# A change to a kernel

A Trainium2 kernel in raw Bass. Each change is traced through the code before it is run; then its result is given, and at the end why.

## The inputs

From the reference program:

~~~python
D_MODEL = 2048
BATCH = 1
SEQ = 256
DEPTH = 1
A_HEADS = 8
A_HEAD_DIM = 128
A_WIDTH = A_HEADS * A_HEAD_DIM
MOBA_BLOCK = 256
MOBA_TOPK = 3
MOBA_QBLOCK = 64
R_HEADS = 4
R_QK_DIM = 256
R_V_DIM = 512
R_QK_WIDTH = R_HEADS * R_QK_DIM
R_V_WIDTH = R_HEADS * R_V_DIM
R_CHUNK = 256
_FF_RAW = -(-8 * D_MODEL // 3)
D_FF = -(-_FF_RAW // 256) * 256
EPS = 1e-6
SEQ_ALIGN = 256
GLA_HEADS = 4
GLA_DK = 128
GLA_DV = 256
GLA_RANK = 16
GLA_TAU = 16.0
GLA_CHUNK = 64
DIFF_HEADS = 4
DIFF_DQK = 128
DIFF_DV = 2 * DIFF_DQK
Q_BLOCK = 128
D_FF_2 = 5632
CONV_W = 3
GLA_QK = GLA_HEADS * GLA_DK
GLA_V = GLA_HEADS * GLA_DV
DIFF_QK = DIFF_HEADS * 2 * DIFF_DQK
DIFF_V = DIFF_HEADS * DIFF_DV
MIX_WIDTH = GLA_V + DIFF_V
IN_SPLITS = (GLA_QK, GLA_QK, GLA_V, GLA_V, GLA_RANK, DIFF_QK, DIFF_QK, DIFF_V)
IN_COLS = sum(IN_SPLITS)
_drawn_inputs = setup_inputs
def setup_inputs(seed=0):
    out = dict(first_inputs(seed))
    for name, value in second_inputs(seed + 1).items():
        if name != "x":
            out[name + "_2"] = value
    return out
def setup_inputs(seed=0):
    import zlib
    import numpy as np
    out = dict(_drawn_inputs(seed))
    spreads = {}
    factors = {'q_norm': 8.0, 'k_norm': 8.0, 'b_alpha_2': 3.052, 'lambda_q1_2': 8.0, 'conv_b_2': 5.383}
    for name, (base, spread) in spreads.items():
        noise = np.random.default_rng([zlib.crc32(name.encode()), seed]).standard_normal(out[name].shape)
        drawn = base * np.exp(spread * noise) if base else spread * noise
        out[name] = __import__('jax').numpy.asarray(drawn.astype(out[name].dtype))
    for name, factor in factors.items():
        out[name] = (out[name] * factor).astype(out[name].dtype)
    return out
~~~

## The kernel

This version passes the check below. Parts that the changes do not touch are left out, as marked.

~~~python
from contextlib import ExitStack
import numpy as np
import concourse.bass as bass
from concourse import mybir
F32 = mybir.dt.float32
F32R = mybir.dt.float32r
ALU = mybir.AluOpType
ACT = mybir.ActivationFunctionType
AX = mybir.AxisListType
P = 128
SEQ = 256
NT = SEQ // P
DM = 2048
KT = DM // P
EPS = 1e-6
CHUNK = 1024
CPB = 8
SLOTS = 4
# ... lines 19 to 21 left out
A_HEADS = 8
LATE = (0, 3, 4, 6)
TURNED_SCALE = (0, 3, 4, 6)
HOSTED = 4
POOL_TILES = ((0, 0), (1, 0), (0, 1))
NORM_AT = (2, 5, 9, 13)
# ... lines 28 to 37 left out
KEPT = 3 * P
GAIN = {"mix": 0, "ffn": 16, "pre2": 32, "ffn2": 48, "q": 64, "k": 65, "lq1": 66, "lk1": 67, "lq2": 68, "lk2": 69}
GAIN_ROWS = 70
# ... lines 41 to 43 left out
    ident = np.eye(P)
# ... lines 45 to 64 left out
    first = np.concatenate([ident, ones, dist], 1)
# ... lines 66 to 69 left out
        self.eng, self.sem, self.base, self.k, self.at = eng, sem, 0, 0, None
# ... lines 71 to 79 left out
        self.base, self.k, self.at = self.base + self.k, 0, None
# ... lines 81 to 85 left out
        self.base, self.k, self.at = self.base + n * self.k, 0, None
def two_blocks(nc, a, out, c_first, c_decay, c_second):
    with ExitStack() as ctx:
# ... lines 89 to 91 left out
        def S(name):
            if name not in sems:
                sems[name] = ctx.enter_context(nc.semaphore(name))
            return sems[name]
        raw = sb("raw", [P, SLOTS, CHUNK])
        whi = sb("whi", [P, SLOTS, CHUNK], F32R)
        wlo = sb("wlo", [P, SLOTS, CHUNK], F32R)
        hT = sb("hT", [P, KT, 2, SEQ], F32R)
        big = sb("big", [P, 48 * SEQ])
        area_d = sb("area_d", [P, NT * DM])
# ... lines 102 to 104 left out
        temp = sb("temp", [P, 2048])
        first = sb("first", [P, 2 * P + KEPT])
        masks = sb("masks", [P, 9 * P + LW])
        gains = sb("gains", [P, GAIN_ROWS])
        conv = sb("conv", [P, CONV_ROWS])
        small = sb("small", [P, 96])
        ident, ones = first[:, 0:P], first[:, P:2 * P]
# ... lines 112 to 115 left out
        tiles_a = area[0].rearrange("p (n t) -> p n t", t=SEQ)
# ... lines 117 to 125 left out
        va = area_g[:, :].rearrange("p (t n) -> p t n", t=NT)
        head_sq, head_root = area_d[:, 1024:1536], area_d[:, 1536:2048]
# ... lines 128 to 134 left out
        oaT = split_e[:, :, :].rearrange("p (h s) t -> p h s t", s=2)
# ... lines 136 to 141 left out
        ps = ctx.enter_context(nc.psum_tensor("ps", [P, 8, 512], F32))
        def halves(x):
            return x.rearrange("p (b a) -> p b a", b=2) if len(x.shape) == 2 else x.rearrange("p n (b a) -> p n b a", b=2)
        def in_turn(x):
            return x.rearrange("p (b a) -> p a b", b=2) if len(x.shape) == 2 else x.rearrange("p n (b a) -> p n a b", b=2)
# ... lines 147 to 161 left out
        recip = keep("recip", 2)
# ... lines 163 to 182 left out
        base, n_blocks = {}, 0
# ... lines 184 to 188 left out
        hi_ready, lo_ready, split_used = S("hi_ready"), S("lo_ready"), S("split_used")
        acc_freed = S("acc_freed")
# ... lines 191 to 208 left out
        def _(sp):
# ... lines 210 to 239 left out
            sp.dma_start(first[:, 0:P], c_first[:, 0:P]).then_inc(S("ident_in"), 16)
# ... lines 241 to 250 left out
            sp.dma_start(first[:, P:2 * P], c_first[:, P:2 * P]).then_inc(S("ones_in"), 16)
# ... lines 252 to 282 left out
        def _(pe):
            def nothing(c):
                pass
            def acc_free(blk, all_of_them=False):
                if isinstance(blk, int) and blk == 0:
                    return
                pe.wait_ge(acc_freed, blk + 1 if all_of_them else blk)
            def chunk_ready(blk, c, turned, upto):
# ... lines 291 to 301 stand in the diff
                        for ft in range(tiles):
                            acc = ps[:, 4 * par + ft, :]
                            f = slice(k2 * 512 + ft * P, k2 * 512 + ft * P + P)
                            if kt == 0 and bank_free is not None:
                                bank_free(ft)
                            pe.matmul(acc, whi[:, c % SLOTS, f], in_turn(hT[:, kt, :, :]), start=(kt == 0), stop=False)
                            mm = pe.matmul(acc[:, 0:SEQ], wlo[:, c % SLOTS, f], in_turn(hT[:, kt, 0, :]), start=False,
                                           stop=(kt == KT - 1))
                    mm.then_inc(split_used, 1)
                    side(c)
# ... lines 312 to 317 left out
            def rows_block(blk, par, turned=None, side=nothing, whole=False, x=lambda kt: hT[:, kt, :, :]):
                acc_free(blk, whole)
                side(-1)
                for c in range(CPB):
                    chunk_ready(blk, c, turned, c + 1)
                    for k2 in range(2):
                        kt = 2 * c + k2
                        for t in range(NT):
                            mm = rows_mm(ps[:, 2 * par + t, :], x(kt), t, c,
                                         slice(k2 * 512, k2 * 512 + 512), kt == 0, kt == KT - 1)
                    mm.then_inc(split_used, 1)
                    side(c)
            def tall_block(blk, bank, x, side=nothing, turned=None, turned0=0, free=None, whole=True, part=None):
# ... lines 331 to 333 left out
                for c in range(CPB if part is None else CPB - 2):
                    chunk_ready(blk, c, turned, turned0 + c // 2 + 1)
                    for hc in range(2):
                        if free is not None and c == 0:
                            free(hc)
                        for t in range(NT):
                            mm = rows_mm(ps[:, bank + 2 * hc + t, :], x(c), t, c,
                                         slice(hc * 512, hc * 512 + 512), c == 0, c == CPB - 1)
                    mm.then_inc(split_used, 1)
                    side(c)
                if part is not None:
                    chunk_ready(blk, CPB - 1, turned, turned0 + CPB // 2)
                    for hc in range(2):
                        for t in range(NT):
                            for c in (CPB - 2, CPB - 1):
                                mm = rows_mm(ps[:, bank + 2 * hc + t, :], x(c), t, c,
                                             slice(hc * 512, hc * 512 + 512), False, c == CPB - 1)
                                if hc == 1 and t == 1:
                                    mm.then_inc(split_used, 1)
                            if hc + t == 1:
                                mm.then_inc(part, 1)
                    side(CPB - 2)
                    side(CPB - 1)
            def pairs(name, n, form, side=None, first_side=None, turned=None, whole=True):
                b, start = base[name], 0
                if first_side is not None:
                    form(b, 0, turned=turned, side=first_side, whole=whole)
                    form(b + 1, 1)
                    start = 1
                if start < n // 2:
                    with pe.Fori(start, n // 2) as i:
                        for par in range(2):
                            form(b + 2 * i + par, par, side=(lambda c: side(c, 2 * i + par)) if side else nothing)
            def turn_group(u, src, j, bank, rows, evicted=0):
                if u == 0:
                    pe.wait_ge(x_in[j % 4], 16 * (j // 4 + 1))
                else:
                    pe.wait_ge(S(f"{'norm_in' if u in LATE else 'rows'}{u}"), rows)
                if evicted:
                    pe.wait_ge(S(f"turned{u}"), evicted)
                for k2 in range(2):
                    for t in range(NT):
                        mm = pe.transpose(ps[:, bank, k2 * SEQ + t * P:k2 * SEQ + t * P + P],
                                          src[:, t, (2 * j + k2) * P:(2 * j + k2 + 1) * P], ident)
                mm.then_inc(S(f"turn{u}"), 1)
            def turn_ahead(u, src, done=0):
                def side(c):
                    for j in ((0, 1) if c < 0 else (c + 2,)):
                        if done <= j < KT // 2:
                            turn_group(u, src, j, 4 + j % 4, j // 2 + (2 if u == 6 and j else 1), max(0, j - 3))
                    if u in TURNED_SCALE and c == CPB - 2:
                        pe.wait_ge(S("diag"), TURNED_SCALE.index(u) + 1)
                        pe.matmul(ps[:, 4, 0:SEQ], ones, scale_diag, start=True, stop=True).then_inc(S("scale"), 1)
                    if u in TURNED_SCALE and c == CPB - 1:
                        pe.wait_ge(S("scaled"), TURNED_SCALE.index(u) + 1)
                return side
            def blank(n, width):
                for _ in range(n):
                    pe.matmul(ps[:, 7, 0:width], temp[:, 0:P], temp[:, 0:width], start=True, stop=True)
            def turn_gains(lo, hi, bank):
                pe.transpose(ps[:, bank, 0:hi - lo], g_rows[0:hi - lo, 3 if lo else 0, :],
                             ident[0:hi - lo, 0:hi - lo]).then_inc(S("gain_t"), 1)
# ... lines 396 to 404 stand in the diff
                if c == CPB - 2:
                    pe.wait_ge(S("ones_in"), 16)
# ... lines 407 to 415 left out
            blank(1, 512)
            pe.wait_ge(S("ident_in"), 16)
# ... lines 418 to 430 stand in the diff
                pe.matmul(ps[:, bank, :], ones_r, sq_lo, start=False, stop=True).then_inc(S("a_ss"), 1)
            def head_norms(pos):
                if pos == 2:
                    pe.wait_ge(acc_freed, base["va"] + 1)
                if pos in NORM_AT:
                    head_sum(pos // 4, 4)
                if pos == 2:
                    pe.wait_ge(S("conv_in"), 48)
                    for n in range(2):
                        mm = pe.transpose(ps[:, 5 + n, 0:half_conv], g_rows[0:half_conv, 1 + n, :], ident[0:half_conv, 0:half_conv])
                    mm.then_inc(S("conv_t"), 1)
# ... lines 442 to 445 left out
            def attention(c, h):
                if c == 0:
                    pe.wait_ge(S("a_q"), h + 1)
                    for t in range(NT):
                        mm = pe.matmul(ps[:, 5, t * P:t * P + (t + 1) * P], qst[:, t * P:t * P + P],
# ... lines 451 to 474 stand in the diff
                    head_sum(h + HOSTED, 6)
            pairs("vr", 4, rows_block, side=attention_and_norm)
            pairs("ga", 4, rows_block, side=lambda c, i: attention(c, 4 + i))
            kst, aT = temp[:, 0:512], temp[:, 512:1024]
            def retention(c, h):
                if c == 0:
                    pe.wait_ge(S("r_k"), h + 1)
                    for jt in range(NT):
                        for d in range(2):
                            mm = pe.matmul(ps[:, 4, jt * SEQ:SEQ + jt * P], kst[:, d * SEQ + jt * P:d * SEQ + jt * P + P],
                                           tiles_b[:, bass.ds(2 * h + d, 1), jt * P:SEQ], start=(d == 0), stop=(d == 1))
                    mm.then_inc(S("r_score"), 1)
# ... lines 487 to 503 left out
            for n in range(4):
                def turn_merged(c):
                    if c == 0 and n == 1:
                        pe.wait_ge(acc_freed, base["or"] + 1)
# ... lines 508 to 518 left out
            for n in range(4):
                def out_side(c):
                    if n == 0:
                        turn_rest(c)
                    if n >= 2 and c == 1:
                        for j in (2 * n - 4, 2 * n - 3):
                            turn_group(3, resid, j, j, n - 1)
                rows_block(base["out"] + n, n, turned=None if n else S("turned2"), side=out_side, x=merged)
            def feed_out(name, u, last_side=nothing, part=None):
# ... lines 528 to 534 stand in the diff
                            pe.wait_ge(acc_freed, b + 1)
                        chunk_ready(blk, c, None, 0)
                        k = c % 4
                        for hc in range(2):
                            for t in range(NT):
                                mm = rows_mm(ps[:, 4 * (c // 4) + 2 * hc + t, :], staged[:, buf, k, :, :], t, c,
                                             slice(hc * 512, hc * 512 + 512), start and k == 0, stop and k == 3)
                        mm.then_inc(split_used, 1)
# ... lines 543 to 552 stand in the diff
                                        mm.then_inc(split_used, 1)
                                if hc + t < 2:
                                    mm.then_inc(part, 1)
# ... lines 556 to 572 left out
            pe.wait_ge(acc_freed, base["gv0"])
            for kt in range(KT):
                mm = pe.matmul(ps[:, 0, :], flat_e[:, kt * 64:kt * 64 + P], hT[:, kt, :, :], start=(kt == 0), stop=(kt == KT - 1))
            mm.then_inc(S("ga_mm"), 1)
            def low_rank(c):
                if c == 1:
                    pe.wait_ge(S("alpha_in"), 32)
                    pe.wait_ge(S("g_ga"), 1)
                    for t in range(NT):
                        mm = pe.matmul(ps[:, 6 + t, :], gaT[:, t * P:t * P + P], area_g[0:17, 0:512], start=True, stop=True)
                    mm.then_inc(S("g_z"), 1)
# ... lines 584 to 586 left out
            def linear_attention(c, h):
                bank, again = gla_bank(h), gla_again(h)
                if c in (0, again):
# ... lines 590 to 595 left out
                    elif h == 2:
                        pe.wait_ge(acc_freed, base["gg1"] + 1)
                    at = slice(t * 512 + h * P, t * 512 + h * P + P)
                    for la in (la_hi, la_lo):
                        for n in range(2):
                            cols = slice(n * 512 * (1 + t), n * 512 * (1 + t) + 512)
                            mm = pe.matmul(ps[:, sum_bank(h, t) + n, :], la[:, at], sums_r[:, cols], start=(la is la_hi), stop=(la is la_lo))
                    mm.then_inc(S("g_sum"), 1)
# ... lines 604 to 625 left out
                def side(c):
                    if c == 0 and h:
                        linear_out(h - 1)
                    linear_attention(c, h)
# ... lines 630 to 643 left out
            def diff_attention(pos):
                if pos == 0:
                    linear_out(G_HEADS - 1)
                if pos == 1:
                    pe.wait_ge(acc_freed, base["dv"] + 2)
                if 1 <= pos <= 4:
                    turn_group(5, rows_d, pos - 1, 4 + (pos - 1) % 2, pos, evicted=max(0, pos - 2))
                for h in at(pos, 7):
# ... lines 652 to 654 left out
                    for kt, t in ((0, 0), (0, 1), (1, 1)):
                        mm = pe.transpose(ps[:, 2, kt * SEQ + t * P:kt * SEQ + t * P + P],
                                          diff[:, (t + kt) * P:(t + kt + 1) * P], ident)
                    mm.then_inc(S("d_turn"), 1)
                for h in at(pos, 3):
                    for c in range(2):
                        for t in range(NT):
                            mm = pe.matmul(ps[:, c, t * P:t * P + (t + 1) * P], tiles_a[:, 2 * h + c, t * P:t * P + P],
                                           tiles_a[:, 8 + 2 * h + c, 0:(t + 1) * P], start=True, stop=True)
                    mm.then_inc(S("d_score"), 1)
# ... lines 665 to 674 left out
            def last_gla(c):
                if c == 1:
                    pe.wait_ge(acc_freed, base["dv"] + 1)
# ... lines 678 to 681 left out
            def last_kept(n):
                def wait(hc):
# ... lines 684 to 687 left out
                    for kept in ("m_kept0", "m_kept1"):
                        pe.wait_ge(S(kept), 2 * n - 1 + hc)
                return wait
            for n in range(4):
                tall_block(base["o2"] + n, 0 if n == 3 else 4, lambda c: hT[:, 8 * (n // 2) + c, :, :],
                           side=lambda c: diff_attention(8 * n + c + CPB) if c >= 0 else None,
                           turned=S("turned5") if n in (0, 2) else None, turned0=4 * (n // 2),
                           free=last_kept(n) if n < 3 else None, whole=False, part=S("o2_part"))
            def keep_warm(n):
                for _ in range(n):
                    pe.matmul(ps[:, 3, 0:SEQ], ident, first[:, 0:SEQ], start=True, stop=True)
# ... lines 699 to 708 stand in the diff
        def _(act):
            own = Chain(act, S("act_own"))
            def nothing(k):
                pass
            def split(blk, c):
                act.wait_ge(loaded[c % SLOTS], 16 * (2 * blk + c // SLOTS + 1))
                if not (isinstance(blk, int) and blk * CPB + c < SLOTS):
                    act.wait_ge(split_used, blk * CPB + c - SLOTS + 1)
                act.activation(whi[:, c % SLOTS, :], raw[:, c % SLOTS, :], ACT.Copy).then_inc(hi_ready, 1)
# ... lines 718 to 727 left out
            def block_done(blk):
                act.wait_ge(split_used, (blk + 1) * CPB)
            def low_sums(blk, par, lo=lo_sum):
                block_done(blk)
                act.wait_ge(acc_freed, blk + 1)
                act.activation(halves(lo.rearrange("p (f t) -> p f t", f=4)),
                               halves_of(ps[:, 4 * par:4 * par + 4, SEQ:]), ACT.Copy)\
                    .then_inc(lo_copied, 1)
            def pairs(name, n, epilogue, side=None, first_side=None):
                b, start = base[name], 0
                if first_side is not None:
                    for par in range(2):
                        ahead(b + par, nothing if par else first_side)
                        epilogue(b + par, par, par)
                    start = 1
                if start < n // 2:
                    with act.Fori(start, n // 2) as i:
                        for par in range(2):
                            ahead(b + 2 * i + par, (lambda k: side(k, 2 * i + par)) if side else nothing)
                            epilogue(b + 2 * i + par, par, 2 * i + par)
            def turn_group(u, j, bank, dst, col0=None):
                act.wait_ge(S(f"turn{u}"), j + 1)
                src = ps[:, bank, :].rearrange("p (k t) -> p k t", k=2)
                if col0 is None:
                    ins = act.activation(dst[:, 2 * j:2 * j + 2, 0, :], src, ACT.Copy)
                else:
                    for k2 in range(2):
# ... lines 755 to 763 stand in the diff
                        if k in todo:
                            squares(u, resid_cols, k, 512, k + (2 if u == 6 else 1))
                        if k == 3:
                            root(u)
                return side
            def squares(u, src, q, width, ready):
# ... lines 770 to 772 left out
                else:
                    act.wait_ge(S(f"norm_in{u}"), ready)
# ... lines 775 to 778 left out
            def root(u):
# ... lines 780 to 788 left out
                act.dma_start(g_rows[at:at + 16, 3, :], a[name].rearrange("l (k d) -> (l k) d", d=P)).then_inc(S("gains_in"), 16)
            for n, name in enumerate(("q_norm", "k_norm")):
                act.dma_start(g_rows[48 + n:49 + n, 3, :], a[name]).then_inc(S("gains_in"), 16)
# ... lines 792 to 810 stand in the diff
                    block_done(blk)
                    for t in range(NT):
                        ins = act.activation(halves(dst[:, t, bass.ds(i * 512, 512)]), halves_of(ps[:, 2 * par + t, :]), func,
                                             scale=late[:, t:t + 1])
                    ins.then_inc(acc_freed, 1)
                return epilogue
            s1, pT = temp[:, 0:512], temp[:, 1024:1536]
            def head_root_of(h, bank, first=False):
                act.wait_ge(S("a_ss"), h + 1)
                if not first:
                    act.wait_ge(S("a_qn"), h)
                act.activation(head_root, ps[:, bank, :], ACT.Sqrt, bias=eps["head"]).then_inc(S("a_root"), 1)
            def head_norms(pos):
# ... lines 824 to 830 stand in the diff
            for n in range(2):
                ahead(base["va"] + n, lambda k: head_norms(8 * n + k) if k >= 0 else None)
                late_rows(va, ACT.Copy)(base["va"] + n, n, n)
            def attention(k, h):
                if k == 1:
                    act.wait_ge(S("a_top"), h + 1)
                    for t in range(NT):
                        kept = s1[:, t * P:t * P + (t + 1) * P]
                        ins = act.activation(kept, kept, ACT.Exp, bias=negtop[:, t:t + 1], scale=A_SCALE, accum_out=total[:, t:t + 1])
                    ins.then_inc(S("a_exp"), 1)
                if k == 3:
# ... lines 842 to 854 stand in the diff
            pairs("ga", 4, late_rows(rows_d, ACT.Sigmoid), side=lambda k, i: attention(k, 4 + i))
            def retention(k, h):
# ... lines 857 to 861 left out
            def silu_in_place(blk, par, i):
                block_done(blk)
                for t in range(NT):
                    acc = ps[:, 2 * par + t, :]
# ... lines 866 to 882 left out
                def side(k):
                    if n == 0 and k in (0, 1):
                        for j in (2 * k + 4, 2 * k + 5):
                            turn_group(2, j, 4 + j % 4, hT)
                    if n >= 2 and k == 1:
                        for j in (2 * n - 4, 2 * n - 3):
                            turn_group(3, j, j, hT, GAIN["ffn"])
                    if n and k == 2:
                        squares(3, resid_cols, n - 1, 512, n)
# ... lines 892 to 894 left out
            def stage(u, i, buf):
                act.activation(staged[:, buf, :, 0, :], hidden[:, bass.ds(4 * i, 4), :], ACT.Copy).then_inc(S(f"stage_hi{u}"), 1)
            def first_stage(u):
                def side(k):
                    if k == 4:
                        act.wait_ge(S(f"hidden{u}"), 2)
                        stage(u, 0, 0)
# ... lines 902 to 916 left out
                    def side(k):
                        if k == SLOTS - 1:
                            act.wait_ge(split_used, blk * CPB)
                            stage(u, i + 1, 1 - buf)
# ... lines 921 to 997 left out
                def side(k):
                    linear_attention(k, h)
                    if k == 4 and h:
                        norm_gla(h - 1)
# ... lines 1002 to 1045 left out
            def keep_m(n, hc):
                at = n * CHUNK + hc * 512
                act.activation(halves(rows_m[:, 0, at:at + 512]), halves_of(ps[:, 4 + 2 * hc, :]), ACT.Copy).then_inc(S("m_kept0"), 1)
# ... lines 1049 to 1088 left out
            def first_squares():
                act.wait_ge(split_used, (base["fo2"] + FBLK) * CPB - 4)
# ... lines 1091 to 1095 left out
            def last_sq(q, t):
                if q + t < 4:
                    act.wait_ge(S("fo2_part"), 2 * t + q - 1)
                else:
                    act.wait_ge(split_used, (base["fo2"] + FBLK) * CPB)
# ... lines 1101 to 1104 left out
            def last_scaled(q, t):
                act.wait_ge(S("y_rstd"), t + 1)
                tile = rows_a[:, t, q * 512:q * 512 + 512]
                act.activation(tile, tile, ACT.Copy, scale=rstd[:, t:t + 1]).then_inc(S("y_scaled"), 1)
            def last_squares():
                last_sq(2, 0)
                last_sq(3, 0)
# ... lines 1112 to 1119 stand in the diff
                    act.wait_ge(S("y_pool"), n + 1)
                    act.dma_start(y_rows[:, t, q * 512:q * 512 + 512], resid[:, t, q * 512:q * 512 + 512]).then_inc(S("stored"), 16)
            later = turn_ahead(6, GAIN["ffn2"], 3, range(4))
# ... lines 1123 to 1135 left out
        def _(dve):
            own = Chain(dve, S("dve_own"))
            def nothing(k):
                pass
            def split(blk, c):
                dve.wait_ge(hi_ready, blk * CPB + c + 1)
                dve.tensor_tensor(wlo[:, c % SLOTS, :], raw[:, c % SLOTS, :], whi[:, c % SLOTS, :].bitcast(F32),
                                  ALU.subtract).then_inc(lo_ready, 1)
# ... lines 1144 to 1153 left out
            def block_done(blk):
                dve.wait_ge(split_used, (blk + 1) * CPB)
            def pairs(name, n, epilogue, side=None, first_side=None, per=0):
                b, start = base[name], 0
                if first_side is not None:
                    for par in range(2):
                        ahead(b + par, nothing if par else first_side)
                        epilogue(b + par, par, par)
                    start = 1
                if start < n // 2:
                    with dve.Fori(start, n // 2) as i:
                        own.begin(i - start, 2 * per)
                        for par in range(2):
                            ahead(b + 2 * i + par, (lambda k: side(k, 2 * i + par)) if side else nothing)
                            epilogue(b + 2 * i + par, par, 2 * i + par)
                    own.end(n // 2 - start)
# ... lines 1170 to 1173 left out
            def turn_group(u, j, bank, dst, col0=None):
                dve.wait_ge(S(f"turn_hi{u}"), j + 1)
                src = ps[:, bank, :].rearrange("p (k t) -> p k t", k=2)
                if col0 is None:
                    ins = dve.tensor_tensor(dst[:, 2 * j:2 * j + 2, 1, :], src, dst[:, 2 * j:2 * j + 2, 0, :].bitcast(F32), ALU.subtract)
                else:
                    for k2 in range(2):
                        kt = 2 * j + k2
# ... lines 1182 to 1190 stand in the diff
                            turn_group(u, j, 4 + j % 4, hT, col0)
                        if j in turn_before:
                            first(j)
                        then(j)
                    if u in LATE:
                        late_scale(u, k)
                return side
# ... lines 1198 to 1216 left out
            dve.sem_inc(acc_freed, 1)
            dve.memset(temp[:, 0:512], 0.0).then_inc(S("blank_ok"), 1)
# ... lines 1219 to 1222 left out
                dve.memset(slopes1[:, h:h + 1], -(2.0 ** -(h + 1)) / A_SCALE)
            for h in range(D_HEADS):
                ins = dve.memset(slopes2[:, h:h + 1], -(2.0 ** (-8.0 * (h + 1) / D_HEADS)) / A_SCALE)
# ... lines 1226 to 1238 stand in the diff
                    dve.wait_ge(S("gain_t"), 2)
                    own(dve.tensor_copy(gains[:, 16:], ps[:, 5, 0:GAIN_ROWS - 16]))
                    g_qk = gains[:, GAIN["q"]:GAIN["k"] + 1]
                    dve.tensor_scalar(g_qk, g_qk, P ** 0.5, None, ALU.mult).then_inc(S("gain_ok"), 1)
            def keep_tiles(dst, nth0, lo=lo_sum):
                def epilogue(blk, par, i):
                    tiles = dst[:, bass.ds(4 * i, 4), :]
                    own(add_low(blk, par, nth0 + i, tiles, lo))
                    scaled(tiles).then_inc(acc_freed, 1)
# ... lines 1248 to 1265 stand in the diff
            ins.then_inc(S("lam_prod"), 1)
            pairs("qkr", 4, keep_tiles(tiles_b, 4), per=1)
            n_cols = 8
# ... lines 1269 to 1292 stand in the diff
            dve.wait_ge(acc_freed, base["va"] + 1)
            for n in range(2):
                ahead(base["va"] + n, lambda k: head_norms(8 * n + k) if k >= 0 else None)
# ... lines 1296 to 1299 left out
            def attention(k, h):
                if k == 0:
                    dve.wait_ge(S("a_score"), h + 1)
                    own(dve.scalar_tensor_tensor(s1[:, 0:KEPT], dist, slopes1[:, bass.ds(h, 1)], ps[:, 5, 0:KEPT], ALU.mult, ALU.add))
                    for t in range(NT):
# ... lines 1305 to 1330 stand in the diff
                if k == 0:
                    dve.wait_ge(S("r_score"), h + 1)
                    dve.tensor_tensor(aT[:, 0:KEPT], ps[:, 4, 0:KEPT], decay[:, bass.ds(h * KEPT, KEPT)], ALU.mult).then_inc(S("r_a"), 1)
# ... lines 1334 to 1350 left out
            def times_silu(blk, par, i):
                dve.wait_ge(S("silu"), i + 1)
                o = halves(resid[:, :, bass.ds(i * 512, 512)])
                dve.tensor_tensor(o, o, halves_of(ps[:, 2 * par:2 * par + 2, :]), ALU.mult).then_inc(acc_freed, 1)
            dve.wait_ge(S("r_done"), R_HEADS)
            pairs("gr", 4, times_silu)
            dve.wait_ge(acc_freed, base["oa"] + 1)
# ... lines 1358 to 1362 left out
            for j in range(2):
# ... lines 1364 to 1366 left out
                for t in range(NT):
                    m = rows_d[:, t, j * CHUNK:(j + 1) * CHUNK].rearrange("p (f n) -> p f n", f=2)
                    acc = ps[:, 4 - 4 * j:8 - 4 * j, :].rearrange("p (f t) n -> p f t n", t=NT)[:, :, t, :]
                    ins = dve.tensor_tensor(halves(m), halves(m), halves_of(acc), ALU.mult)
                ins.then_inc(acc_freed, 1)
            dve.wait_ge(acc_freed, base["or"] + 1)
            for n in range(4):
# ... lines 1374 to 1377 left out
                blk, par = base["or"] + n, 2 + n % 2
# ... lines 1379 to 1384 left out
                dve.sem_inc(acc_freed, 1)
# ... lines 1386 to 1540 left out
                def side(k):
                    linear_attention(k, h)
                    if h and k == 3 + h:
                        head_out(h - 1)
# ... lines 1545 to 1670 left out
            def conv_sum(blk, i, nth):
                own(add_low(blk, 0, nth, conv_in[:, :, 2:]))
                dve.sem_inc(acc_freed, 1)
# ... lines 1674 to 1691 left out
            def up_ready(blk, i, nth):
                dve.wait_ge(S("hidden1"), i + 1)
                own(add_low(blk, 1, nth, prod_t))
                scaled(prod_t).then_inc(acc_freed, 1)
# ... lines 1696 to 1712 left out
                dve.tensor_reduce(sumsq[:, t:t + 1], parts[:, 4 * t:4 * t + 4], AX.X, ALU.add).then_inc(S("norm_sum"), 1)
            def out_sum(q, t):
                cs = slice(q * 512, q * 512 + 512)
# ... lines 1716 to 1725 stand in the diff
                dve.wait_ge(S("norm_sq"), NORMS.index(8) + 1 + t)
                dve.reciprocal(rstd[:, t:t + 1], sumsq[:, t:t + 1]).then_inc(S("y_rstd"), 1)
# ... lines 1728 to 1733 left out
        def _(pool):
# ... lines 1735 to 1739 left out
            pool.wait_ge(S("turned0"), 6)
            taps = a["conv_w_2"].rearrange("l w (f d) -> (l w f) d", d=P)
            pool.dma_start(g_rows[0:half_conv, 1, :], taps[0:half_conv, :]).then_inc(S("conv_in"), 16)
            pool.dma_start(g_rows[0:half_conv // 2, 2, :], taps[half_conv:, :]).then_inc(S("conv_in"), 16)
            pool.dma_start(g_rows[half_conv // 2:half_conv, 2, :], a["conv_b_2"].rearrange("l (f d) -> (l f) d", d=P))\
                .then_inc(S("conv_in"), 16)
# ... lines 1746 to 1757 stand in the diff
            pool.tensor_copy(kst, tiles_b[:, 8:10, :]).then_inc(S("r_k"), 1)
            with pool.Fori(1, R_HEADS) as h:
                pool.wait_ge(S("r_score"), h)
                pool.tensor_copy(kst, tiles_b[:, bass.ds(8 + 2 * h, 2), :]).then_inc(S("r_k"), 1)
# ... lines 1762 to 1767 left out
            def hidden_of(u, name):
                with pool.Fori(0, FBLK) as i:
                    pool.wait_ge(S(f"gate{u}"), i + 2)
                    pool.wait_ge(acc_freed, base[name] + 2 * i + 3)
                    pool.tensor_tensor(hidden[:, bass.ds(4 * i, 4), :], up4, prod, ALU.mult).then_inc(S(f"hidden{u}"), 1)
# ... lines 1773 to 1808 left out
~~~

## The check

Each version is built for the chip and then run in the instruction-level simulator with its race detector on. The run must end, and the outputs must be finite and agree with the reference within bounds. A version can fail by a data race, a semaphore race, a deadlock, NaN or inf, wrong values, a read of memory that it has not written, or a refusal by the build. The simulator fills memory that was never written with NaN and refuses most reads of bytes that still belong to an earlier tile. The race detector takes semaphore waits and drains, with what follows from them, as order. Queue order serves between TensorE's matmuls and transposes, except in the row-tile case below; on another engine it does not order a compute instruction's write after an earlier compute instruction's read, whatever the distance. It also counts as data races, when nothing orders them, two engines on one PSUM bank and 32-partition quadrant, reads included; two matmuls from different row tiles of one tiling mode into one bank and quadrant; and two Pool instructions in which different Q7 cores both read or both write the same 16 partitions, the cores being counted from each operand's start partition. A wait on an engine's compute instruction covers its earlier compute instructions. Most reads of SBUF or PSUM bytes last written under another tensor's name are refused, padding included.

## Change 1, to the kernel above

~~~diff
--- before.py
+++ after.py
@@ -291,11 +291,29 @@
                 if turned is not None:
                     pe.wait_ge(turned, upto)
                 pe.wait_ge(lo_ready, blk * CPB + c + 1)
-            def cols_block(blk, par, turned=None, side=nothing, whole=False, tiles=4, bank_free=None):
+            def apart_chunk(c, par, turned):
+                pe.wait_ge(turned, c + 1)
+                for w, ready in ((whi, hi_ready), (wlo, lo_ready)):
+                    pe.wait_ge(ready, c + 1)
+                    for k2 in range(2):
+                        kt = 2 * c + k2
+                        for ft in range(4):
+                            acc = ps[:, 4 * par + ft, :]
+                            f = slice(k2 * 512 + ft * P, k2 * 512 + ft * P + P)
+                            if w is whi:
+                                mm = pe.matmul(acc, w[:, c, f], in_turn(hT[:, kt, :, :]), start=(kt == 0), stop=False)
+                            else:
+                                mm = pe.matmul(acc[:, 0:SEQ], w[:, c, f], in_turn(hT[:, kt, 0, :]), start=False, stop=False)
+                return mm
+            def cols_block(blk, par, turned=None, side=nothing, whole=False, tiles=4, bank_free=None, apart=0):
                 if whole is not None:
                     acc_free(blk, whole)
                 side(-1)
                 for c in range(CPB):
+                    if c < apart:
+                        apart_chunk(c, par, turned).then_inc(split_used, 1)
+                        side(c)
+                        continue
                     chunk_ready(blk, c, turned, c + 1)
                     for k2 in range(2):
                         kt = 2 * c + k2
@@ -396,9 +414,8 @@
             def first_side(c):
                 if c < 0:
                     turn_group(0, resid, 0, 4, 0)
-                    blank(4, SEQ)
+                    blank(2, SEQ)
                     turn_group(0, resid, 1, 5, 0)
-                    blank(2, SEQ)
                     pe.wait_ge(S("gain_ok"), 1)
                 elif c + 2 < KT // 2:
                     turn_group(0, resid, c + 2, 4 + (c + 2) % 4, 0, max(0, c - 1))
@@ -418,13 +435,13 @@
             pe.wait_ge(S("mix_in"), 16)
             turn_gains(0, 16, 0)
             blank(1, SEQ)
-            cols_block(0, 0, turned=S("turned0"), side=first_side, whole=True)
+            cols_block(0, 0, turned=S("turned0"), side=first_side, whole=True, apart=SLOTS)
             cols_block(1, 1)
             with pe.Fori(1, 2) as i:
                 for par in range(2):
                     cols_block(2 * i + par, par)
             pairs("qkr", 4, cols_block)
-            s1, qst, pT, on = temp[:, 0:512], temp[:, 512:768], temp[:, 1024:1536], temp[:, 1536:1792]
+            s1, qst, pT, vst = temp[:, 0:512], temp[:, 512:768], temp[:, 1024:1536], temp[:, 1536:1792]
             def head_sum(h, bank):
                 pe.wait_ge(S("a_sq_lo"), h + 1)
                 pe.matmul(ps[:, bank, :], ones_r, sq_hi, start=True, stop=False)
@@ -451,24 +468,18 @@
                                        tiles_a[:, bass.ds(8 + h, 1), 0:(t + 1) * P], start=True, stop=True)
                     mm.then_inc(S("a_score"), 1)
                 if c == 3:
-                    pe.wait_ge(S("a_exp"), h + 1)
+                    pe.wait_ge(S("a_p"), h + 1)
                     for kt, t in ((0, 0), (0, 1), (1, 1)):
                         mm = pe.transpose(ps[:, 6, kt * SEQ + t * P:kt * SEQ + t * P + P],
                                           s1[:, (t + kt) * P:(t + kt + 1) * P], ident)
                     mm.then_inc(S("a_turn"), 1)
                 if c == 4:
                     pe.wait_ge(S("a_pT"), h + 1)
-                    v = [va[:, kt, bass.ds(h * P, P)] for kt in range(NT)]
-                    pe.matmul(ps[:, 7, 0:P], pT[:, 0:P], v[0], start=True, stop=True)
-                    pe.matmul(ps[:, 7, P:2 * P], pT[:, P:2 * P], v[0], start=True, stop=False)
-                    pe.matmul(ps[:, 7, P:2 * P], pT[:, SEQ + P:2 * SEQ], v[1], start=False, stop=True)\
-                        .then_inc(S("a_o"), 1)
-                if c == 6:
-                    pe.wait_ge(S("a_on"), h + 1)
+                    pe.wait_ge(S("a_v"), h + 1)
                     pe.wait_ge(S("a_done"), h + 1)
-                    for t in range(NT):
-                        mm = pe.transpose(ps[:, 4, t * P:t * P + P], on[:, t * P:t * P + P], ident)
-                    mm.then_inc(S("a_oT"), 1)
+                    pe.matmul(ps[:, 7, 0:SEQ], vst[:, 0:P], pT[:, 0:SEQ], start=True, stop=False)
+                    pe.matmul(ps[:, 7, P:SEQ], vst[:, P:2 * P], pT[:, SEQ + P:2 * SEQ], start=False, stop=True)\
+                        .then_inc(S("a_oT"), 1)
             def attention_and_norm(c, h):
                 attention(c, h)
                 if c == 5:
@@ -528,7 +539,7 @@
                 b = base[name]
                 def one(i, blk, buf, start, stop, part=None):
                     pe.wait_ge(S(f"staged{u}"), i + 1)
-                    for c in range(CPB if part is None else CPB - 2):
+                    for c in range(CPB if part is None else CPB - 3):
                         if start and c == 0:
                             pe.wait_ge(acc_freed, b)
                         if start and c == 4:
@@ -543,10 +554,11 @@
                         if stop:
                             last_side(c)
                     if part is not None:
-                        chunk_ready(blk, CPB - 1, None, 0)
                         for t in range(NT):
                             for hc in range(2):
-                                for c in (CPB - 2, CPB - 1):
+                                for c in range(CPB - 3, CPB):
+                                    if t + hc == 0:
+                                        chunk_ready(blk, c, None, 0)
                                     mm = rows_mm(ps[:, 4 + 2 * hc + t, :], staged[:, buf, c % 4, :, :], t, c,
                                                  slice(hc * 512, hc * 512 + 512), False, c == CPB - 1)
                                     if hc == 1 and t == 1:
@@ -699,10 +711,10 @@
             later = turn_ahead(6, resid)
             def turn_ff2(c):
                 if c < 0:
-                    keep_warm(7)
+                    keep_warm(5)
                 later(c)
                 if c < 0:
-                    keep_warm(3)
+                    keep_warm(1)
             pairs("ff2", 2 * FBLK, cols_block, first_side=turn_ff2, turned=S("turned6"))
             feed_out("fo2", 1, part=S("fo2_part"))
         @block.scalar
@@ -755,9 +767,9 @@
                         ins = act.activation(dst[:, 2 * j + k2, 0, :], src[:, k2, :], ACT.Copy,
                                              scale=gains[:, col0 + 2 * j + k2:col0 + 2 * j + k2 + 1])
                 ins.then_inc(S(f"turn_hi{u}"), 1)
-            def turn_ahead(u, col0, done=0, todo=()):
+            def turn_ahead(u, col0, done=0, todo=(), lead=3):
                 def side(k):
-                    for j in ((0, 1, 2) if k < 0 else (k + 3,)):
+                    for j in ((0, 1, 2) if k < 0 else (k + lead,)):
                         if done <= j < KT // 2:
                             turn_group(u, j, 4 + j % 4, hT, col0)
                     if u in LATE:
@@ -792,19 +804,22 @@
             act.wait_ge(S("eps_ok"), 1)
             root_ready()
             act.wait_ge(S("gain_ok"), 1)
-            for j in range(2):
-                turn_group(0, j, 4 + j, hT, GAIN["mix"])
-                split(0, j)
-            for c in range(2, SLOTS):
+            for c in range(SLOTS):
+                turn_group(0, c, 4 + c, hT, GAIN["mix"])
                 split(0, c)
-                turn_group(0, c, 4 + c, hT, GAIN["mix"])
-            pairs("qk", 4, lambda blk, par, i: low_sums(blk, par), first_side=turn_ahead(0, GAIN["mix"], 4, range(4)))
-            def head_square_hi(h):
-                act.wait_ge(S("a_sq"), h + 1)
+            pairs("qk", 4, lambda blk, par, i: low_sums(blk, par), first_side=turn_ahead(0, GAIN["mix"], 4, range(4), lead=4))
+            def head_squares(h, again=True):
+                if again:
+                    act.wait_ge(S("a_sq_lo"), h)
+                for n in range(2):
+                    ins = act.activation(head_sq[:, n * SEQ:n * SEQ + SEQ].rearrange("p (n t) -> p n t", n=1),
+                                         tiles_a[:, bass.ds(A_HEADS * n + h, 1), :], ACT.Square)
+                own(ins)
                 act.activation(sq_hi, head_sq, ACT.Copy).then_inc(S("a_sq_hi"), 1)
             act.wait_ge(S("ones_in"), 16)
             act.activation(ones_r, ones, ACT.Copy)
-            head_square_hi(0)
+            act.wait_ge(acc_freed, base["qkr"] + 1)
+            head_squares(0, False)
             pairs("qkr", 4, lambda blk, par, i: low_sums(blk, par))
             def late_rows(dst, func):
                 def epilogue(blk, par, i):
@@ -824,7 +839,7 @@
                 if pos in NORM_AT:
                     head_root_of(pos // 4, 4, pos == 2)
                     if pos // 4 + 1 < HOSTED:
-                        head_square_hi(pos // 4 + 1)
+                        head_squares(pos // 4 + 1)
                 if pos == 15:
                     act.wait_ge(S("lam_sum"), 1)
                     act.activation(lam, ps[:, 7, 0:2], ACT.Exp).then_inc(S("lam_exp"), 1)
@@ -842,13 +857,13 @@
                     act.wait_ge(S("a_turn"), h + 1)
                     act.activation(pT[:, 0:SEQ], ps[:, 6, 0:SEQ], ACT.Copy)
                     act.activation(pT[:, SEQ + P:], ps[:, 6, SEQ + P:], ACT.Copy).then_inc(S("a_pT"), 1)
-                if k == 6:
+                if k == 4:
                     act.wait_ge(S("a_oT"), h + 1)
-                    act.activation(oaT[:, bass.ds(h, 1), 0, :], ps[:, 4, 0:SEQ], ACT.Copy).then_inc(S("a_hi"), 1)
+                    act.activation(oaT[:, bass.ds(h, 1), 0, :], ps[:, 7, 0:SEQ], ACT.Copy).then_inc(S("a_hi"), 1)
             def attention_and_norm(k, h):
                 attention(k, h)
                 if k == 3:
-                    head_square_hi(h + HOSTED)
+                    head_squares(h + HOSTED)
                 if k == 5:
                     head_root_of(h + HOSTED, 6)
             pairs("vr", 4, late_rows(rows_c, ACT.Copy), side=attention_and_norm)
@@ -1112,8 +1127,8 @@
                 last_root(0)
                 last_sq(2, 1)
                 last_scaled(0, 0)
+                last_scaled(1, 0)
                 last_sq(3, 1)
-                last_scaled(1, 0)
                 last_root(1)
                 last_scaled(0, 1)
                 for n, (q, t) in enumerate(POOL_TILES):
@@ -1182,9 +1197,9 @@
                         ins = dve.scalar_tensor_tensor(dst[:, kt, 1, :], src[:, k2, :], gains[:, col0 + kt:col0 + kt + 1],
                                                        dst[:, kt, 0, :].bitcast(F32), ALU.mult, ALU.subtract)
                 ins.then_inc(S(f"turned{u}"), 1)
-            def turn_ahead(u, col0, done=0, first=nothing, then=nothing, turn_before=()):
+            def turn_ahead(u, col0, done=0, first=nothing, then=nothing, turn_before=(), lead=3):
                 def side(k):
-                    for j in ((0, 1, 2) if k < 0 else (k + 3,)):
+                    for j in ((0, 1, 2) if k < 0 else (k + lead,)):
                         if j not in turn_before:
                             first(j)
                         if done <= j < KT // 2:
@@ -1226,13 +1241,10 @@
             own(ins)
             dve.wait_ge(S("gain_t"), 1)
             dve.tensor_copy(gains[:, 0:16], ps[:, 0, 0:16]).then_inc(S("gain_ok"), 1)
-            for j in range(2):
-                turn_group(0, j, 4 + j, hT, GAIN["mix"])
-                split(0, j)
-            for c in range(2, SLOTS):
+            for c in range(SLOTS):
+                turn_group(0, c, 4 + c, hT, GAIN["mix"])
                 split(0, c)
-                turn_group(0, c, 4 + c, hT, GAIN["mix"])
-            first_turns = turn_ahead(0, GAIN["mix"], 4)
+            first_turns = turn_ahead(0, GAIN["mix"], 4, lead=4)
             def first_block(k):
                 first_turns(k)
                 if k == CPB - 2:
@@ -1248,18 +1260,11 @@
                 return epilogue
             def no_epilogue(blk, par, i):
                 pass
-            s1, on = temp[:, 0:512], temp[:, 1536:1792]
+            s1 = temp[:, 0:512]
             def head_tiles(h):
                 return [tiles_a[:, bass.ds(A_HEADS * n + h, 1), :] for n in range(2)]
-            def head_squares(h, again=True):
-                if again:
-                    dve.wait_ge(S("a_sq_lo"), h)
-                for n, x in enumerate(head_tiles(h)):
-                    ins = dve.tensor_tensor(head_sq[:, n * SEQ:n * SEQ + SEQ].rearrange("p (n t) -> p n t", n=1), x, x, ALU.mult)
-                ins.then_inc(S("a_sq"), 1)
             pairs("qk", 4, keep_tiles(tiles_a, 0), first_side=first_block, per=1)
             dve.wait_ge(acc_freed, base["qkr"] + 1)
-            head_squares(0, False)
             for n in range(2):
                 lq, lk = GAIN["lq1"] + 2 * n, GAIN["lk1"] + 2 * n
                 ins = dve.tensor_tensor(lamprod[:, n:n + 1], gains[:, lq:lq + 1], gains[:, lk:lk + 1], ALU.mult)
@@ -1269,24 +1274,25 @@
             def head_square_lo(h):
                 dve.wait_ge(S("a_sq_hi"), h + 1)
                 dve.tensor_tensor(sq_lo, head_sq, sq_hi.bitcast(F32), ALU.subtract).then_inc(S("a_sq_lo"), 1)
-            def head_scale(h):
+            def head_scale(h, n):
                 dve.wait_ge(S("a_root"), h + 1)
-                own(dve.reciprocal(head_root, head_root))
-                for n, x in enumerate(head_tiles(h)):
-                    root = head_root[:, n * SEQ:n * SEQ + SEQ].rearrange("p (n t) -> p n t", n=1)
-                    ins = dve.scalar_tensor_tensor(x, x, gains[:, GAIN["q"] + n:GAIN["q"] + n + 1], root, ALU.mult, ALU.mult)
-                ins.then_inc(S("a_qn"), 1)
+                x, root = head_tiles(h)[n], head_root[:, n * SEQ:n * SEQ + SEQ]
+                own(dve.reciprocal(root, root))
+                ins = dve.scalar_tensor_tensor(x, x, gains[:, GAIN["q"] + n:GAIN["q"] + n + 1],
+                                               root.rearrange("p (n t) -> p n t", n=1), ALU.mult, ALU.mult)
+                if n == 1:
+                    ins.then_inc(S("a_qn"), 1)
             def head_norms(pos):
                 if pos == 0:
                     head_square_lo(0)
-                if pos % 4 == 1 and pos // 4 + 1 < HOSTED:
-                    head_squares(pos // 4 + 1)
                 if pos - 1 in NORM_AT:
                     h = pos // 4
                     dve.wait_ge(S("a_root"), h + 1)
                     if h + 1 < HOSTED:
                         head_square_lo(h + 1)
-                    head_scale(h)
+                    head_scale(h, 0)
+                if pos - 2 in NORM_AT:
+                    head_scale((pos - 1) // 4, 1)
                 if pos == 3:
                     dve.wait_ge(S("conv_t"), 1)
                     own(dve.tensor_copy(conv[:, :].rearrange("p (n f) -> p n f", n=2), ps[:, 5:7, 0:half_conv]))
@@ -1305,26 +1311,24 @@
                         ins = dve.tensor_reduce(top[:, t:t + 1], s1[:, t * P:t * P + (t + 1) * P], AX.X, ALU.max)
                     own(ins)
                     dve.tensor_scalar(negtop, top, -A_SCALE, None, ALU.mult).then_inc(S("a_top"), 1)
-                if k == 4:
+                if k == 1:
                     dve.wait_ge(S("a_exp"), h + 1)
                     own(dve.reciprocal(recip, total))
-                    dve.wait_ge(S("a_o"), h + 1)
-                    for t in range(NT):
-                        ins = dve.tensor_scalar(on[:, t * P:t * P + P], ps[:, 7, t * P:t * P + P], recip[:, t:t + 1], None, ALU.mult)
-                    ins.then_inc(S("a_on"), 1)
-                if k == 6:
+                    for t in range(NT):
+                        kept = s1[:, t * P:t * P + (t + 1) * P]
+                        ins = dve.tensor_scalar(kept, kept, recip[:, t:t + 1], None, ALU.mult)
+                    ins.then_inc(S("a_p"), 1)
+                if k == 4:
                     dve.wait_ge(S("a_hi"), h + 1)
-                    dve.tensor_tensor(oaT[:, bass.ds(h, 1), 1, :], ps[:, 4, 0:SEQ], oaT[:, bass.ds(h, 1), 0, :].bitcast(F32),
+                    dve.tensor_tensor(oaT[:, bass.ds(h, 1), 1, :], ps[:, 7, 0:SEQ], oaT[:, bass.ds(h, 1), 0, :].bitcast(F32),
                                       ALU.subtract).then_inc(S("a_done"), 1)
             def attention_and_norm(k, h):
                 attention(k, h)
-                if k == 2:
-                    head_squares(h + HOSTED)
                 if k == 3:
                     head_square_lo(h + HOSTED)
-                if k == 6:
-                    head_scale(h + HOSTED)
-            pairs("vr", 4, no_epilogue, side=attention_and_norm, per=4)
+                if k in (6, 7):
+                    head_scale(h + HOSTED, k - 6)
+            pairs("vr", 4, no_epilogue, side=attention_and_norm, per=5)
             pairs("ga", 4, no_epilogue, side=lambda k, i: attention(k, 4 + i), per=3)
             aT = temp[:, 512:1024]
             def retention(k, h):
@@ -1716,10 +1720,10 @@
                 r = halves(resid[:, t, cs])
                 dve.scalar_tensor_tensor(r, out_tile(q, t), rstd[:, t:t + 1], r, ALU.mult, ALU.add).then_inc(S("y_ready"), 1)
             for t in range(NT):
+                if t == 1:
+                    out_sum(3, 0)
                 dve.wait_ge(S("last_sq"), 2 * t + 1)
                 own(out_gain(2, t))
-                if t == 1:
-                    out_sum(3, 0)
                 dve.wait_ge(S("last_sq"), 2 * t + 2)
                 out_rstd(t)
                 own(out_gain(3, t))
@@ -1746,12 +1750,17 @@
             pool.dma_start(dist, c_first[:, 2 * P:]).then_inc(S("dist_in"), 16)
             pool.dma_start(decay, c_decay).then_inc(S("decay_in"), 16)
             q_st = temp[:, 512:768].rearrange("p (n t) -> p n t", n=1)
+            v_st = temp[:, 1536:1792].rearrange("p (t d) -> p t d", t=NT)
             pool.wait_ge(S("a_qn"), 1)
             pool.tensor_copy(q_st, tiles_a[:, 0:1, :]).then_inc(S("a_q"), 1)
+            pool.wait_ge(acc_freed, base["va"] + 3)
+            pool.tensor_copy(v_st, va[:, :, 0:P]).then_inc(S("a_v"), 1)
             with pool.Fori(1, A_HEADS) as h:
                 pool.wait_ge(S("a_qn"), h + 1)
                 pool.wait_ge(S("a_score"), h)
                 pool.tensor_copy(q_st, tiles_a[:, bass.ds(h, 1), :]).then_inc(S("a_q"), 1)
+                pool.wait_ge(S("a_oT"), h)
+                pool.tensor_copy(v_st, va[:, :, bass.ds(h * P, P)]).then_inc(S("a_v"), 1)
             kst = temp[:, 0:512].rearrange("p (d t) -> p d t", d=2)
             pool.wait_ge(S("a_done"), A_HEADS + 1)
             pool.wait_ge(S("decay_in"), 16)
~~~

### Trace

1. Hunks in order.
- PE `apart_chunk`, `cols_block(apart=)`: banks 0 to 3, `hi_ready`, `lo_ready`, `split_used`.
- `first_side`: fewer `blank` matmuls on bank 7.
- Block 0 gets `apart=SLOTS`; `on` becomes `vst` (temp 1536:1792).
- PE attention: waits `a_p` and `a_v`; two matmuls give the transposed output in bank 7.
- `feed_out`: the held-back tail grows from 2 to 3 chunks.
- `keep_warm` counts: bank 3.
- ACT `turn_ahead(lead=)`; first four chunks turn before split; `head_squares` moves from DVE to ACT with `own(ins)`; `a_oT` read at k 4 from bank 7; `last_scaled(1, 0)` earlier.
- DVE: `lead`, no `head_squares`, split `head_scale`, softmax scaling at k 1, `per=5`, `out_sum(3, 0)` earlier.
- Pool: stages V in `v_st`, incrementing `a_v`.

2. `apart_chunk`. For c=0 it waits `turned0` 1 and `hi_ready` 1, runs 8 hi matmuls, waits `lo_ready` 1, runs 8 lo matmuls. `start=(kt == 0)` falls on the first write of each of banks 0 to 3, and the lo matmul on columns 0:SEQ adds after it. Could ACT refill `whi` while DVE still reads it? `split_used` rides on the last lo matmul, behind the `lo_ready` wait, so both readers are done.

3. Deadlock in block 0? PE issues turn groups 0 and 1 in `side(-1)`, group 2 after chunk 0, group 3 after chunk 1. ACT runs turn 0, split 0, turn 1, split 1, turn 2 (`turn0` 3, needs chunk 0, whose hi and lo are split), split 2, turn 3 (needs chunk 1). With `lead=4`, k=0 takes group 4, issued after chunk 2; k=2 takes group 6, issued after chunk 4, which needs the split of chunk 4 and turn 4, both belonging to k=0. k=3 takes group 7, issued after chunk 5. The body of `ahead` is left out, but neither order within one k closes a cycle. Bank 4 is rewritten only after `turned0` 1.

4. Attention arithmetic. `s1` rows 0:128 and 128:384 are scaled by `recip[:, t]`, transposed to pT 0:256 (keys 0) and 384:512 (keys 1). `vst[:, 0:P]` with pT 0:256 starts bank 7 columns 0:256; `vst[:, P:2P]` adds into 128:256. By the Trainium skill's PSUM page the second matmul adds because the first set the bits there, and `last_mm` has no effect. Result is [d, q], as `oaT` wants.

5. Attention ordering for h. DVE k 0 gives `a_top`, ACT `a_exp`, DVE `a_p`, PE `a_turn`, ACT `a_pT`, PE `a_oT`, ACT `a_hi`, DVE `a_done`. The next `s1` and `recip` writes follow DVE's `a_hi` wait, hence the transposes and the old scaling. Bank 7 is rewritten after `a_done`; bank 6's `head_root` read precedes `a_exp`, which leads to `a_p`. No overlap.

6. Pool. First V copy waits `acc_freed` `base["va"] + 3`. With the seed increment, block b done gives b+2, so both va blocks are finished. Later copies wait `a_oT` h, PE's last read of the old `vst`. The waits on `a_qn` h+1 are met: heads 0 to 3 in va, heads 4 to 7 in vr. Both operands start at partition 0, in SBUF. Closed.

7. DVE `head_scale`. Positions 3 and 4 take head 0, 6 and 7 head 1, 10 and 11 head 2, 14 and 15 head 3, since (pos-1)//4 is 0, 1, 2, 3. `a_qn` comes with n=1 and each next root at 5, 9, 13 waits for it. Count of `own` in a vr trip: two in k 0, one in k 1, one each at k 6 and 7: five, matching `per=5`. The DVE chain keeps its count through `own.begin(i - start, 2 * per)` and `own.end`.

8. ACT `head_squares`. It now holds an `own`:
`own(ins)` then `act.activation(sq_hi, head_sq, ACT.Copy)`.
The Copy reads the `head_sq` the two Squares wrote, on the same engine. Head 0 is straight-line, and heads 1 to 3 run in `for n in range(2)` in Python: one number per call. Heads 4 to 7 are called from `attention_and_norm` under `pairs("vr", 4, ...)`. ACT's `pairs` prints `with act.Fori(start, n // 2) as i:` followed directly by `for par in range(2):`. Is there a begin or end for ACT's chain? None; its signature has no `per`, and the call passes none.

9. Run the loop by hand. Let the chain stand at B before vr. The body is written once, with calls numbered B+1 (par 0) and B+2 (par 1). Trip 0: increment to B+1, wait B+1; increment to B+2, wait B+2; correct. Trip 1 (heads 6 and 7): the semaphore already holds B+2 when head 6's Squares are issued, and the wait for B+1 passes at once; head 7 waits B+2, already met too. Chain's call body is left out, but its printed state is `base, k, at`, with `at` cleared to None and `end` adding `n * k`: a trip number can enter only through `begin`.

10. Does anything else order head 6's Copy after its Squares? `act.wait_ge(S("a_sq_lo"), h)` stands before the Squares, and nothing but the stale wait lies between. The ACT queue is strict FIFO for issue; the Trainium skill's Vector page reports a ScalarE accumulator output read stale by the next op without a semaphore, and the check takes waits and drains as order. So the Copy's read of `head_sq` is unordered with the Squares' write. After the loop the count is also two behind, so later ACT `own` waits can pass early.

11. Tail. `feed_out` waits chunks 5, 6, 7 in the first (t, hc) group, in slots 1, 2, 3; three `split_used` increments come at t=hc=1, and `part` keeps three. ACT's `first_squares` target, total minus 4, is met after chunk 3. `last_scaled(1, 0)` needs `y_rstd` 1, which needs `last_sq` 2 only. Some calls of `out_sum` are left out. Fewer warm matmuls remove no data.

12. Forecast: the attention rewrite is sound in its printed lines. The certain fault is the ACT chain used in a hardware loop without its trip base: in trip 1 of vr, `sq_hi` is read out of `head_sq` with only a stale wait behind the Squares. That should be reported as a data race on `head_sq`, before any wrong value is compared.

Verdict before the run: it fails with a data race (chance of passing: 10 in 100).

### Result

The version failed with a data race.

~~~text
RaceCondition: Single-core race (core 0)
READ(area_d) without proper synchronization with prior op WRITE(area_d) which is Activation instruction #193, but this READ is only synchronized with Activation instructions through #188.
Prior Instruction I-10208 : ACT Activation out=[dt.float32@area_d_set+1024:[[4096, 128], [1, 256]]] in=[dt.float32@big_set:R[Activation_tmp_10206][[12288, 128], [1, 256]], 0, 1, 0] func=ActivationFunctionType.Square 
Current Instruction I-10219 : ACT Activation wait:S[act_own]>=5 out=[dt.float32r@split_e_set+2048:[[4096, 128], [1, 512]]] in=[dt.float32@area_d_set+1024:[[4096, 128], [1, 512]], 0, 1, 0] func=ActivationFunctionType.Copy  update:S[a_sq_hi]++1
~~~

## Trying a fix

Steps 8 to 10 found it: I-10208 is the first Square of `head_squares`, I-10219 its Copy, and `act_own>=5` the stale wait; the Copy's order reaches only #188 while #193 is needed. A wait counted by head needs no trip base and leaves ACT's chain unchanged.

~~~diff
--- before.py
+++ after.py
@@ -815,5 +815,6 @@
                     ins = act.activation(head_sq[:, n * SEQ:n * SEQ + SEQ].rearrange("p (n t) -> p n t", n=1),
                                          tiles_a[:, bass.ds(A_HEADS * n + h, 1), :], ACT.Square)
-                own(ins)
+                ins.then_inc(S("a_sq"), 1)
+                act.wait_ge(S("a_sq"), h + 1)
                 act.activation(sq_hi, head_sq, ACT.Copy).then_inc(S("a_sq_hi"), 1)
             act.wait_ge(S("ones_in"), 16)
~~~

Each head adds one to `a_sq` on its second Square, heads 0 to 7 in order, so h + 1 is exact in both trips and covers both Squares. The name has no other printed user since the change dropped the DVE ones. `act_own` gets no unmatched increments in the loop. The main risk is a second fault, hidden so far, in the new V staging, the bank 7 reuse or the tail; their printed waits hold together. Chance of passing: 81 in 100.

The patched version passed the check.

The run confirms that a wait on `a_sq` of h + 1 orders each head's Copy behind both Squares, and that no second fault stood behind the first in the check; the patched version was not run on a chip. The patch cures the fault, adds no order beyond what `own(ins)` was meant to give, and keeps the whole change. The `#188` in the message is the limit of all the order that the Copy had, from every wait before it; it does not show that the `act_own` wait alone reaches #188. The staging of V, the bank 7 reuse and the tail passed together with it, so no hunk is proven alone.

## Why change 1 failed

The rule that decides the case is the check's: between two ACT instructions only waits and drains, with what follows from them, order a read after a write. Before the change DVE wrote the squares, and ACT's Copy waited `S("a_sq"), h + 1`, a value that follows the head through the loop.

On a chip, the Trainium skill's Vector page says AWS's compiler treats a same-engine read after write as needing a semaphore, but its measured cases are a `tensor_reduce` statistic used as the next op's scalar operand, Vector tails and a ScalarE accumulator, not this pair. Not run: harm is unclear, also because `sq_lo` subtracts `sq_hi` and may make up much of a stale value.

The trace in hindsight. The forecast was right and by the right cause, found in steps 8 to 10. Step 9 rested on the left-out body of `Chain`, but reasoned from its printed fields.

Step 11 is false in "needs `last_sq` 2 only": `y_rstd` also waits `norm_sq`, which closes too if `last_root(0)`, standing earlier on ACT, feeds it. Step 3 leaned on the unseen `ahead`, and step 11 on unseen calls of `out_sum`; the patched version's run bears out both orders in the simulator, as it does the attention rewrite.

Two slips change no conclusion. Step 4 says rows where 0:128 and 128:384 are columns of `s1`. Step 7 counts five `own` calls in a vr trip, but five belong to one block; a trip holds two blocks, so ten, which is the `2 * per` that `own.begin` takes.

Step 10's second fault, later `own` waits two behind, is gone with the repair, which takes this `own` call out of the loop.

To carry over. When work moves to another engine and a cross-engine semaphore is replaced by that engine's own chain, check every hardware loop that calls it: unless something else orders the pair or the semaphore is reset each trip, the wait must grow with the trip, for example by a loop-based value or a begin and end on that engine.
